# A change to a kernel

A Trainium2 kernel in raw Bass for eight cores. Each change is traced through the code before it is run; then its result is given, and at the end why.

## The inputs

From the reference program:

~~~python
D_MODEL = 1024
BATCH = 1
SEQ = 1024
DEPTH = 2
DEC_BATCH = 8
DEC_SEQ = 4
PAST_LEN = 2048
PAGE_SIZE = 128
D_MIX = D_MODEL
D_A = D_MIX // 2
HEAD_A = 64
N_HEADS_A = D_A // HEAD_A
LORA_W = 64
LORA_A = 64
LORA_G = 128
D_A_PROJ = 3 * D_A + LORA_W + LORA_A + LORA_G
SPLITS_A = (D_A, 2 * D_A, 3 * D_A, 3 * D_A + LORA_W, 3 * D_A + LORA_W + LORA_A)
D_B = D_MIX - D_A
S5_GROUP = 16
N_GROUPS_B = D_B // S5_GROUP
S5_STATE = 64
D_IN_AB = D_A_PROJ + D_B
HEAD_C = 128
HALF_C = HEAD_C // 2
N_HEADS_C = D_MIX // HEAD_C
SCALE_C = HALF_C ** -0.5
Q_BLOCK = 128
D_FF = 4 * D_MODEL
RMS_EPS = 1e-6
GN_EPS = 64e-5
DECAY_SCALE = math.exp(-0.5)
LAMBDA_INIT = 0.8 - 0.6 * math.exp(-0.3 * 1)
NEG_INF = -1e30
F32 = jnp.float32
kernel_name = 'hybrid_rwkv7_s5_diffattn_decoder_step'
~~~

The reference program's inputs, by name, type and shape, before any split over the cores:

~~~text
x_prompt: float32 [1, 1024, 1024]
x_sample: float32 [8, 4, 1024]
state_shift: float32 [8, 1792]
state_wkv: float32 [8, 8, 64, 64]
state_ssm_re: float32 [8, 32, 64]
state_ssm_im: float32 [8, 32, 64]
cache_k: float32 [160, 128, 8, 128]
cache_v: float32 [160, 128, 8, 128]
page_table: int32 [8, 16]
c_prompt: float32 [1, 1024]
c_sample: float32 [8, 1024]
norm_mix: float32 [2, 1024]
norm_mlp: float32 [2, 1024]
norm_f: float32 [1024]
w_ada: float32 [2, 1024, 6144]
b_ada: float32 [2, 6144]
w_out: float32 [2, 1024, 1024]
w_up: float32 [2, 1024, 4096]
w_down: float32 [2, 4096, 1024]
w_in_ab: float32 [1024, 2304]
rwkv_mu: float32 [1792]
rwkv_w0: float32 [512]
rwkv_w_up: float32 [64, 512]
rwkv_a0: float32 [512]
rwkv_a_up: float32 [64, 512]
rwkv_g_up: float32 [128, 512]
rwkv_k_k: float32 [512]
rwkv_k_a: float32 [512]
rwkv_r_k: float32 [8, 64]
rwkv_lnx_w: float32 [512]
rwkv_lnx_b: float32 [512]
s5_lam_re: float32 [32, 64]
s5_lam_im: float32 [32, 64]
s5_log_dt: float32 [32]
s5_b_re: float32 [32, 64, 16]
s5_b_im: float32 [32, 64, 16]
s5_c_re: float32 [32, 16, 64]
s5_c_im: float32 [32, 16, 64]
s5_d: float32 [32, 16]
s5_w_glu: float32 [512, 512]
s5_b_glu: float32 [512]
diff_w_qkv: float32 [1024, 3072]
diff_lq1: float32 [64]
diff_lk1: float32 [64]
diff_lq2: float32 [64]
diff_lk2: float32 [64]
diff_subln: float32 [128]
~~~

## The kernel

This version passes the check below. Parts that the changes do not touch are left out, as marked.

~~~python
import math
from contextlib import ExitStack
import numpy as np
import concourse.bass as bass
from concourse import mybir
F32 = mybir.dt.float32
I32 = mybir.dt.int32
F32R = mybir.dt.float32r
ALU = mybir.AluOpType
ACT = mybir.ActivationFunctionType
AX = mybir.AxisListType
P = 128
D = 1024
KT = D // P
CORES = 8
TP, NB, TS = 1024, 1, 4
# ... lines 17 to 25 left out
N_PAIR = 4
ZT = 14
C64 = 64
# ... lines 29 to 35 left out
EPS, GN_EPS = 1e-6, 64e-5
# ... lines 37 to 42 left out
KK_MIN, KK_SCALE = 1e-24, 2.0 ** 40
# ... lines 44 to 46 left out
for _name, _rows in (("norm_mix", 16), ("norm_mlp", 16), ("norm_f", 8), ("rwkv_mu", 14), ("rwkv_w0", 4),
                     ("rwkv_a0", 4), ("rwkv_k_k", 4), ("rwkv_k_a", 4), ("rwkv_r_k", 4), ("rwkv_lnx_w", 4),
                     ("rwkv_lnx_b", 4), ("s5_b_glu", 4), ("diff_subln", 1)):
    VEC[_name] = (sum(n for _, n in VEC.values()), _rows)
N_VEC = sum(n for _, n in VEC.values())
# ... lines 52 to 56 left out
AT_U = AT_IN + 1 + 2 * N_PAIR + ADA_S5[0] - ADA_FIRST
# ... lines 58 to 67 left out
def ada_batch(j):
    first = ADA_FIRST + j * ADA_PAIR
    return range(first, first + ADA_PAIR if j < N_PAIR - 1 else ADA_S5[0])
def pair_order():
    yield from (("rk", 0), ("v", 0))
    for j in range(N_PAIR):
        if j + 1 < N_PAIR:
# ... lines 75 to 94 left out
    before = [i for i in range(n) if slot_of(i) == slot_of(n)]
# ... lines 96 to 114 left out
    items = ada[:ADA_FIRST] + dense(w_in, 0, 1536, 1)
    for kind, n in pair_order():
        items.append({"rk": [(w_in, n * P, P), (w_in, 512 + n * P, P)], "v": [(w_in, 1024 + n * P, P)]}.get(kind) or ada[n])
    items += dense(w_in, 0, 1792, 2) + [ada[n] for n in ADA_S5] + [[(w["s5_w_glu"], 0, 512)]]
    items += dense(w["w_out"][0], 0, 0, 4) + grouped_mlp(0)
    items += dense(w["diff_w_qkv"], 0, 1024, 8) + dense(w["diff_w_qkv"], 0, 0, 4)
    items += dense(w["w_out"][1], 0, 0, 4) + mlp(1)
    assert len(items) == N_ITEMS
    return items
KIND = {step: kind for kind, steps in {
    "start": "step masks gain keep consts cond_sig silu vecs_turned cond_turned condT lam_dots lam_exps xin_turned xin_copied "
             "mod_sums mod_copied mod_turned mod_biased",
    "norm": "squares ssq sq_added std h_ready h_scaled h_hi y_hi y_split",
    "split": "w_hi w_split split_used hid_sq hid_hi",
# ... lines 129 to 137 stand in the diff
             "level_copied level_p2 rhs_ready xy xy_copied zq zt_first zt_ready q_first rw_free o_read "
             "states_turned states_copied",
    "state": "state state_new",
    "s5": "shift_turned shout_ready u_done u_copied s5_turned crow_turned crow_copied ut_turned ut_copied toeplitz by_used etx_turned rotated tm_made us_turned us_saved ut_zero "
          "etx_copied ety_turned ety_copied left h_states y_done gelu_done y_turned y_copied s5_states_turned "
          "sfin_rows d_rows dt_exp angles s5_funcs powers input_powers glu_sig glu_used",
    "attend": "v_done v_copied qs_saved k_turned scores scores_free row_max probs pt_turned pt_copied o_done "
              "o_copied",
    "sample": "qpad_zero qpad s_new page_turned page_copied page_scored page_used s_max s_exp s_coef pts_done "
              "pts_copied os_ready os_copied os_turned os_done o_sq o_std o_normed",
    "own": "x_own h_own k_own v_own q_own own_done own_free own_squares own_summed own_std own_x own_h own_hidden own_relu",
}.items() for step in steps.split()}
class Ledger:
    def __init__(self, nc, ctx, known):
# ... lines 152 to 157 left out
    def sig(self, engine, *steps, by=1):
        name = f"{engine}_{KIND.get(steps[0][0], steps[0][0])}"
        self.count[name] = self.count.get(name, 0) + by
        for step in steps:
            self.at[step] = (name, self.count[name])
        return self.sem(name), by
    def when(self, *step):
        if self.known is None:
            return self.sem("first_build"), 1
        name, value = self.known[step]
        return self.sem(name), value
    def own(self, engine, step):
        name = f"{engine}_{KIND.get(step[0], step[0])}"
        return self.sem(name), self.count[name]
class Region:
    def __init__(self, buf, size):
        self.buf, self.size, self.at = buf, size, 0
    def take(self, *shape, parts=P):
        n = int(np.prod(shape))
# ... lines 177 to 179 left out
        if len(shape) == 1:
            return ap
        names = " ".join(f"d{i}" for i in range(len(shape)))
        return ap.rearrange(f"p ({names}) -> p {names}", **{f"d{i}": s for i, s in enumerate(shape)})
def mid(ap, n):
    return ap.unsqueeze(1).to_broadcast([ap.shape[0], n, ap.shape[1]])
def rep(ap, n):
    return ap.unsqueeze(len(ap.shape)).to_broadcast(list(ap.shape) + [n])
def smp(ap):
    return ap[:, TP:T].rearrange("p (b q) -> p b q", q=TS)
S5_ROWS = ("LOGDT", "LI", "DT", "AR", "AI", "MAG8", "FR", "FI", "C1", "S1", "A4R", "A4I", "P8C", "P8S", "LR", "DC",
           "TH", "W1", "W2", "W3", "W4")
U64, UI64, U16, NUI64, L16, L32, L64 = range(7)
U4, UI4, U4B, NUI4, L4 = range(5)
U_HALF = L8 + 1
U_UNITS = 2 * U_HALF
N_TILE, N_STAGE, TILE_LAG = TP // P, 13, 7
N_ALL = N_PAIR * N_TILE
# ... lines 198 to 204 stand in the diff
        old = (n - 1, i + TILE_LAG) if 0 < n <= N_ALL and i + TILE_LAG < N_STAGE else None
        new = (n, i) if 0 <= n < N_ALL else None
        prep = (n + 1, i) if n + 1 < N_ALL else None
        g, t = divmod(s - N_STAGE, TILE_LAG)
        post = (g, t) if 0 <= g < N_ALL and t < N_POST else None
        step = s - SAMPLE_FIRST if 0 <= s - SAMPLE_FIRST < SAMPLE_STEPS else None
        yield s, old, new, prep, post, step
def fill_plan():
    plan, period = {}, TILE_LAG * N_TILE
    for j in range(N_PAIR - 1):
        first, last = (period * j if j else -TILE_LAG), period * (j + 1) - TILE_LAG
        steps = [("z", j + 1, *divmod(i, KT)) for i in range(3 * len(CHUNKS) * KT)]
        for s in range(first, last):
            plan[s] = steps[len(steps) * (s - first) // (last - first):len(steps) * (s + 1 - first) // (last - first)]
# ... lines 219 to 221 left out
    for i, n in enumerate(ada_batch(N_PAIR - 1)):
        s = period * (N_PAIR - 1) + 3 * i + 1
# ... lines 224 to 226 left out
def fill_banks():
    bank, before, last, u = {}, {}, {6: None, 7: None}, 0
    for s in sorted(PLAN):
        for kind, x, n, k in PLAN[s]:
# ... lines 231 to 233 left out
            b = 6 if kind == "ada" and x in ada_batch(N_PAIR - 1) else 6 + u % 2
# ... lines 235 to 242 left out
def place(g):
    j, k = divmod(g, N_TILE)
    return j, k, slice(k * P, k * P + P)
def sets_before_scan():
    yield from (("z", 0), ("z", 1), ("z", 2), ("lw", 0), ("la", 0), ("z", 3), ("lw", 1), ("la", 1), ("z", 4))
    for j in range(2, N_PAIR):
        yield from (("lw", j), ("la", j))
class Memory:
    def __init__(self, nc, ctx):
        def sb(name, shape, dt=F32):
            return ctx.enter_context(nc.sbuf_tensor(name, shape, dt))
# ... lines 254 to 275 left out
        self.msk4 = sb("msk4", [N16, 5, N16])
# ... lines 277 to 287 left out
        self.xo = sb("x_own", [P, KT, TO])[:, :, :]
# ... lines 289 to 293 left out
        self.eps = sb("eps", [P, 4])
        self.banks = ctx.enter_context(nc.psum_tensor("banks", [P, 8, 512], F32))
# ... lines 296 to 316 left out
        self.BON, self.QO = r.take(4, P), r.take(2, P)
        self.Lc, self.E2, self.Am, self.SQ, self.RK = (r.take(P) for _ in range(5))
        self.rowm = r.take(P)
        self.LWA = self.xbuf.rearrange("p (i j t) -> p i j t", i=2, j=N_PAIR)
# ... lines 321 to 324 left out
        self.SF = r.take(N_PAIR, C64)
        self.fewZ, self.few_row = r.take(N_PAIR, 3, TS), r.take(N16)
        self.few_lc, self.few_e2, self.few_sq, self.few_rk, self.few_rn, self.few_kn, self.few_bon, self.few_qo, self.few_rv = (
            r.take(N16) for _ in range(9))
        self.few_e1 = r.take(N_PAIR, TS + 1)
        self.RN, self.KN, self.SQo, self.RV = (r.take(P) for _ in range(4))
        assert r.at <= 3072
        r.at = 3072
        self.G3 = r.take(2, 2, 3, C64)
        self.few_kr, self.few_ka, self.few_kb = (r.take(2, N16) for _ in range(3))
        self.few_kah = r.take(2, 2, N16)
        self.few_zt, self.few_qt, self.few_v = r.take(N16), r.take(N16), r.take(N16)
        self.few_pw, self.few_ff = r.take(2, N16, parts=N16), r.take(2, N16, parts=N16)
        self.nc_vector = nc.vector
        xo = self.xo.rearrange("p k t -> p (k t)")
        self.SOUT = xo[0:C64, 0:1024].rearrange("p (i c) -> p i c", i=2)
        self.few_rows = self.msk4[:, 1, TS - 1:N16:TS]
        self.half = xo[:, 1024:1026]
        self.kac = xo[:, 1026:1030]
        r = Region(self.Z[:, 0, :, :].rearrange("p i t -> p (i t)"), 3 * T)
        self.fewM = r.take(4, P, parts=N16)
        self.fewKB = r.take(2, N_PAIR, P, parts=N16)
        self.fewRHS, self.fewXY = r.take(2, 2, C64, parts=N16), r.take(2, 2, C64, parts=N16)
        self.few_s, self.few_s1, self.few_tt = (r.take(N_PAIR, C64) for _ in range(3))
        self.fewG, self.fewG3 = r.take(2, 4, N16, parts=N16), r.take(2, N16, parts=N16)
        r = Region(self.xbuf, KT * T)
        self.U = r.take(N_G, L8, G_CH)
        self.yT = r.take(4, T)
        r = Region(work, WORK)
        self.UsA = r.take(N_G, TS, G_CH, parts=NB)
        self.Us4 = r.take(N_G * G_CH, parts=NS)
        self.PWR, self.PWI = r.take(N_G, L8), r.take(N_G, L8)
        self.RPR, self.RPI = r.take(N_G, L8 - 1), r.take(N_G, L8 - 1)
        self.EC, self.ES = r.take(N_G, 17), r.take(N_G, 17)
        self.FC, self.FS = r.take(N_G, 8), r.take(N_G, 8)
        r.at = 6144
        self.BX, self.BY, self.CX, self.CY = (r.take(N_G, G_CH) for _ in range(4))
# ... lines 362 to 381 left out
        self.ETy, self.G1, self.G2, self.q3 = (r.take(8, P) for _ in range(4))
# ... lines 383 to 411 left out
        self.g_m, self.g_f, self.gn, self.sf = (r.take(KT, TO) for _ in range(4))
# ... lines 413 to 434 left out
        led = Ledger(nc, ctx, known)
# ... lines 436 to 443 left out
def sync_program(nc, block, led, m, a, o):
    sig, when = led.sig, led.when
    @block.sync
    def _(sp):
        stream = weight_stream(a)
        def weights(first, last):
            for n in range(first, last):
# ... lines 451 to 455 left out
                for src, c0, cols in stream[n]:
                    kt = src.shape[0] // P
# ... lines 458 to 475 left out
def gpsimd_program(nc, block, led, m, a, o):
    sig, when = led.sig, led.when
    @block.gpsimd
    def _(pool):
        def do(ins, *steps):
            steps = steps or (("step",),)
            ins.then_inc(*sig("pool", *steps))
            pool.wait_ge(*led.own("pool", steps[0]))
# ... lines 484 to 494 left out
        def block_diagonal(ap, n):
            blocks = ap.shape[1] // n
# ... lines 497 to 499 left out
            sel(v, ALU.is_ge, 0, [[-n, blocks], [0, n]], 1)
            sel(v, ALU.is_ge, n - 1, [[n, blocks], [0, n]], -1)
        block_diagonal(m.bd1[:, :], C64)
        for mk, n, kind in ([(m.msk[:, i, :], n, kind) for i, n, kind in
                             ((U16, 16, "u"), (U64, 64, "u"), (UI64, 64, "ui"), (L16, 16, "l"),
                              (L32, 32, "l"), (L64, 64, "l"))] +
                            [(m.msk4[:, i, :], 4, kind) for i, kind in ((U4, "u"), (UI4, "ui"), (U4B, "u"), (L4, "l"))]):
            cols = mk.shape[1]
            block_diagonal(mk, n)
            if kind == "u":
                sel(mk, ALU.is_gt, 0, [[1, cols]], -1)
            elif kind == "ui":
                sel(mk, ALU.is_ge, 0, [[1, cols]], -1)
            else:
                sel(mk, ALU.is_gt, 0, [[-1, cols]], 1)
# ... lines 515 to 523 stand in the diff
        for h in range(2):
            dma(m.s5rows[0:32, 0, 64 * h:64 * h + 64], a["s5_lam_re"], ("s5_in",))
            dma(m.s5rows[0:32, 1, 64 * h:64 * h + 64], a["s5_lam_im"], ("s5_in",))
            hs = slice(64 * h, 64 * h + 64)
            for dst, src in ((m.BX, ("s5_b_re", "s5_b_im")[h]), (m.BY, ("s5_b_im", "s5_b_re")[h])):
                dma(dst[hs, :, :], a[src].rearrange("g p n -> p g n"), ("s5_in",))
        dma(m.c["LOGDT"], a["s5_log_dt"].rearrange("(o g) -> o g", o=1).to_broadcast([P, N_G]), ("s5_in",))
        dma(m.s5rows[0:32, 2, 0:16], a["s5_d"], ("s5_in",))
        pool.wait_ge(*when("states_copied"))
        dma(o["p_wkv"][0].rearrange("h v k -> v h k"), m.SOUT[:, 0, :].rearrange("p (h k) -> p h k", k=C64), ("sout_out",))
        pool.wait_ge(*when("shout_ready"))
        dma(o["p_shift"], m.shout[0:1, :], ("shift_out",))
        dma(o["s_shift"], m.shout[1:ND, :], ("shift_out",))
        for i in range(4):
# ... lines 538 to 586 left out
def tensor_program(nc, block, led, m):
    sig, when = led.sig, led.when
    banks = m.banks
    @block.tensor
    def _(pe):
        def mm(out, lhsT, rhs, start=True, stop=True):
            return nc.tensor.matmul(out, lhsT, rhs, start=start, stop=stop)
        def tr(out, in_):
            k = in_.shape[0]
# ... lines 596 to 758 left out
        for s, old, new, prep, post, step in slots():
# ... lines 760 to 762 left out
            tensor_rwkv_around(pe, led, m, mm, s % TILE_LAG, prep, post)
# ... lines 764 to 767 left out
        for j in range(N_PAIR):
# ... lines 769 to 929 left out
def tensor_rwkv_stage(pe, led, m, mm, tr, g, stage):
    sig, when = led.sig, led.when
    j, _, cols = place(g)
    banks, p = m.banks, g % 2
    a, b, c = 4, 2 * p, 2 * p + 1
    FF, FT, PW, TM, XY, KR, KA, KB = m.FF, m.FT, m.PW, m.TM, m.XY, m.KR[:, g % 3, :, :], m.KA[:, p, :, :], m.KB[:, p, :, :]
# ... lines 936 to 939 left out
    def cell(bank, ch, i, n=1):
# ... lines 941 to 995 left out
    elif stage in (S_L1, S_M1):
# ... lines 997 to 1006 left out
    elif stage in (S_L2, S_M2):
# ... lines 1008 to 1039 left out
    else:
        ch = stage - S_C0
        bank, k = (a, b)[ch], g % N_TILE
# ... lines 1043 to 1053 left out
def tensor_rwkv_around(pe, led, m, mm, i, prep, post):
    sig, when = led.sig, led.when
    around, g, q = m.banks[:, 5, :], prep and prep[0], post and post[0]
    def sums(at, lhs, rhs, step):
        mm(around[:, at * P:at * P + P], lhs, rhs).then_inc(*sig("pe", step))
    if i == 1:
        if post:
            pe.wait_ge(*when("qo_sq", q))
            sums(1, m.bd1[:, :], m.SQo, ("var_sum", q))
        if prep:
# ... lines 1064 to 1067 left out
    elif i == 3:
        if post:
            pe.wait_ge(*when("var_read", q))
        if prep:
            pe.wait_ge(*when("kk_clamped", g))
            sums(2, m.bd1[:, :], m.RK, ("bonus_sum", g))
        if post:
            j, _, cols = place(q)
            sums(3, m.lorw[:, 1, j * P:j * P + P], m.sgd[:, cols], ("gate_sum", q))
    elif i == TILE_LAG - 1 and post:
        pe.wait_ge(*when("rw_free", q))
        sums(0, m.bd1[:, :], m.QO[:, q % 2, :], ("mean_sum", q))
def tensor_few(pe, led, m, mm, tr, step):
    sig, when = led.sig, led.when
    bank = m.banks[:, 7, :]
    rows = m.banks[0:N16, 7, :]
    halves = (slice(0, C64), slice(C64, P))
    A_KK, A_RK, D_T, A_RB = range(4)
    units = [(j, h, hs) for j in range(N_PAIR) for h, hs in enumerate(halves)]
    if step == 1:
# ... lines 1088 to 1090 left out
        mm(bank[:, 0:N16], m.bd1[:, :], m.few_sq)
        mm(bank[:, N16:2 * N16], m.bd1[:, :], m.few_rk)
        for j in range(N_PAIR):
# ... lines 1094 to 1107 left out
    elif step == 9:
        pe.wait_ge(*when("few_masked"))
        for h in range(2):
            mm(rows[:, h * N16:h * N16 + N16], m.fewG[:, h, D_T, :], m.fewG3[:, h, :])
            last = mm(rows[:, 64 + h * C64:64 + h * C64 + C64], m.fewG[:, h, A_KK, :], m.fewM[:, 2, halves[h]])
        last.then_inc(*sig("pe", ("few_d2",)))
    elif step == 11:
        pe.wait_ge(*when("few_d2_copied"))
        for h in range(2):
            last = mm(rows[:, h * N16:h * N16 + N16], m.few_pw[:, h, :], m.few_ff[:, h, :])
        last.then_inc(*sig("pe", ("few_d4",)))
    elif step == 13:
        pe.wait_ge(*when("few_f"))
        for h in range(2):
            last = mm(rows[:, h * P:h * P + P], m.few_ff[:, h, :], m.fewRHS[:, h, :, :])
        last.then_inc(*sig("pe", ("few_xy",)))
    elif step == 15:
        pe.wait_ge(*when("few_xy_copied"))
# ... lines 1126 to 1131 left out
        last.then_inc(*sig("pe", ("few_zq",)))
    elif step == 17:
        pe.wait_ge(*when("few_zq_copied"))
        for j, h, hs in units:
            out = bank[hs, j * C64:j * C64 + C64]
            mm(out, m.fewKB[:, 0, j, hs], m.fewM[:, 2, hs], True, False)
            mm(out, m.fewKB[:, 1, j, hs], m.fewXY[:, 1, h, :], False, True)
        for j, h, hs in units:
            last = mm(bank[hs, 256 + j * TS:256 + j * TS + TS], m.few_s[hs, j, :], m.few_zt[hs, j * TS:j * TS + TS])
        last.then_inc(*sig("pe", ("few_du",)))
    elif step == 19:
        pe.wait_ge(*when("few_du_copied"))
        for j, h, hs in units:
            mm(bank[hs, j * C64:j * C64 + C64], m.few_tt[hs, j, :], m.few_s[hs, j, :])
        mm(bank[:, 256:256 + N16], m.bd1[:, :], m.few_qo).then_inc(*sig("pe", ("few_state",)))
    elif step == 21:
        pe.wait_ge(*when("few_square"))
        mm(bank[:, 0:N16], m.bd1[:, :], m.few_sq)
# ... lines 1150 to 1156 stand in the diff
        last.then_inc(*sig("pe", ("few_out",)))
def tensor_s5(pe, led, m, mm, tr, ada):
    sig, when = led.sig, led.when
    banks = m.banks
    def groups(q):
        return [(gg, 8 * q + gg, (gg % 2) * 256) for gg in range(8)]
    def turn_inputs(q):
        if q:
            pe.wait_ge(*when("rotated", q - 1))
        for gg, g, c0 in groups(q):
            last = tr(banks[:, gg // 2, c0:c0 + P], m.U[:, g, :, :].rearrange("p j n -> p (j n)"))
        last.then_inc(*sig("pe", ("ut_turned", q)))
    def toeplitz(q):
        if q:
            pe.wait_ge(*when("by_used", q - 1))
        pe.wait_ge(*when("powers", q))
        for gg, g, _ in groups(q):
# ... lines 1174 to 1200 left out
    def outputs(q):
# ... lines 1202 to 1204 left out
        for gg, g, _ in groups(q):
# ... lines 1206 to 1251 left out
    sig, when = led.sig, led.when
    banks = m.banks
# ... lines 1254 to 1320 left out
def vector_program(nc, block, led, m):
    sig, when = led.sig, led.when
    banks, v = m.banks, nc.vector
    vec = m.vec
    @block.vector
    def _(ve):
        def do(ins, *steps):
            steps = steps or (("step",),)
            ins.then_inc(*sig("vector", *steps))
            ve.wait_ge(*led.own("vector", steps[0]))
        def tt(out, x, y, op, *steps):
            do(v.tensor_tensor(out, x, y, op), *steps)
        def ts(out, x, s1, o1, s2=None, o2=None, steps=()):
            do(v.tensor_scalar(out, x, s1, None, o1) if o2 is None else v.tensor_scalar(out, x, s1, s2, o1, o2), *steps)
        def stt(out, x, s, y, o1, o2, *steps):
# ... lines 1336 to 1345 left out
        V_ = dict(ve=ve, do=do, tt=tt, ts=ts, stt=stt, cp=cp, red=red)
# ... lines 1347 to 1422 left out
        do(v.memset(m.few_row[:, 0:N16:TS], 0.0))
# ... lines 1424 to 1428 left out
        ts(m.kac, m.vecT[:, r:r + N_PAIR], -1.0, ALU.mult, 1.0, ALU.add, steps=[("vecs_made",)])
        def z_mixed(n, c, bank, *steps):
# ... lines 1431 to 1433 left out
            def add(t, cnt, src, *done):
                stt(Z[:, t:t + cnt], src, mu, Z[:, t:t + cnt], ALU.mult, ALU.add, *done)
# ... lines 1436 to 1456 left out
        for s, old, new, prep, post, step in slots():
            for tile in (old, new):
                if tile:
                    vector_rwkv_stage(led, m, V_, *tile)
            if prep:
                vector_rwkv_prep(led, m, V_, *prep)
            if post:
                vector_rwkv_post(led, m, V_, *post)
            if step is not None:
                vector_few(led, m, V_, step)
            fill(late)
            late = PLAN.get(s, ())
        vector_s5(nc, led, m, V_)
# ... lines 1470 to 1482 left out
        def residual_tile(k, gate):
# ... lines 1484 to 1487 left out
            stt(two, banks[:, s:s + 2, 0:CH], gate[:, 0:1], two, ALU.mult, ALU.add)
            stt(x[:, 2 * CH:TP], banks[:, s + 2, 0:TAIL], gate[:, 0:1], x[:, 2 * CH:TP], ALU.mult, ALU.add)
            return n, x[:, TP:T], banks[:, s + 2, TAIL:TAIL + NS], gate[:, 1:2]
        def residual(n, x, ps, gate, *steps):
            stt(x, ps, gate, x, ALU.mult, ALU.add, ("set_free", n), *steps)
# ... lines 1493 to 1503 left out
        def hidden_square(g, t):
            n, _ = next_set()
# ... lines 1506 to 1537 left out
        for _ in range(8):
            next_set()
        def own_rows(dst, block, n, *steps):
            ts(dst, block(0), m.core[:, 1:2], ALU.mult)
            for c in range(1, n):
                stt(dst, block(c), m.core[:, 1 + c:2 + c], dst, ALU.mult, ALU.add, *(steps if c == n - 1 else []))
# ... lines 1544 to 1547 left out
        own_columns(m.xo, m.xT, ("x_own",))
        cp(m.rstd_own[:, OWN:TO], m.rstd[:, TP:T])
        own_rows(m.rstd_own[:, 0:OWN], lambda c: m.rstd[:, c * OWN:c * OWN + OWN], CORES)
        tt(m.ho, m.xo, mid(m.rstd_own, KT), ALU.mult)
# ... lines 1552 to 1564 left out
        for s in range(H_C + 1):
# ... lines 1566 to 1572 left out
            if s >= 1:
# ... lines 1574 to 1578 left out
                stt(P0, P1, st[:, 8:9], P0, ALU.mult, ALU.add, ("probs", s - 1))
        vector_sample_attention(nc, led, m, V_)
# ... lines 1581 to 1586 left out
        stt(m.oo, m.oo, m.st[:, 0, 0:1], m.ro, ALU.mult, ALU.mult, ("o_normed",))
        n_own = [4]
        def own_residual(gate, step):
            for k in range(4):
# ... lines 1591 to 1596 left out
                tt(m.xo[:, ks, :], m.xo[:, ks, :], m.sqo[:, ks, :], ALU.add, *([("own_x", step)] if k == 3 else []))
        def own_norm(step):
            rstd = m.ro[:, 0, :]
            ve.wait_ge(*when("own_std", step))
            tt(m.ho, m.xo, mid(rstd, KT), ALU.mult)
# ... lines 1602 to 1619 left out
def masked_grams(m, tt, stt, p, full, single, g):
    F = m.FF[:, 2 * p:2 * p + 2, :]
    tt(m.G4[:, p, :, :, :], full, m.msk[:, 0:4, 0:C64].unsqueeze(1).to_broadcast([P, 2, 4, C64]), ALU.mult)
    tt(m.G3[:, p, :, :, :], single.unsqueeze(2).to_broadcast([P, 2, 3, C64]),
       m.msk[:, 4:7, 0:C64].unsqueeze(1).to_broadcast([P, 2, 3, C64]), ALU.mult, ("gram_masked", g))
    stt(F, m.G4[:, p, :, 2, :], -1.0, mid(m.eye, 2), ALU.mult, ALU.add, ("f_first", g))
def vector_rwkv_stage(led, m, V_, g, stage):
    ve, do, tt, ts, stt, cp = (V_[x] for x in ("ve", "do", "tt", "ts", "stt", "cp"))
    when, banks, p = led.when, m.banks, g % 2
    j, k, _ = place(g)
    a, b, c = 4, 2 * p, 2 * p + 1
    KR1, QO = m.KR[:, g % 3, 1, :], m.QO[:, p, :]
    us = slice(2 * p, 2 * p + 2)
    F, PW = m.FF[:, us, :], m.PW
    def cells(bank, first=0):
        return banks[:, bank, first * C64:first * C64 + P].rearrange("p (u t) -> p u t", t=C64)
    if stage == S_TM:
        ve.wait_ge(*when("grams", g))
        masked_grams(m, tt, stt, p, banks[:, b:c + 1, 0:256].rearrange("p h (i t) -> p h i t", t=C64),
# ... lines 1639 to 1652 left out
    elif stage in (S_L1, S_M1):
# ... lines 1654 to 1656 left out
    elif stage in (S_L2, S_M2):
# ... lines 1658 to 1665 left out
    elif stage in (S_C0, S_C1):
        ch = stage - S_C0
        q, bank = 2 * k + ch, (a, b)[ch]
        Q, _, D = (m.QTD[:, 2 * p + ch, i, :] for i in range(3))
        if ch == 0:
            ve.wait_ge(*when("q_copied", g))
        stt(m.S1, m.S, m.E1[:, g % 3, ch, C64:C64 + 1], D, ALU.mult, ALU.add)
        ve.wait_ge(*when("state_new", g, ch))
        if q == 2 * N_TILE - 1:
# ... lines 1675 to 1678 left out
        tt(QO[:, ch * C64:ch * C64 + C64], banks[:, bank, 0:C64], Q, ALU.add, ("o_read", g, ch), *([("rw_free", g)] if ch else []))
def vector_rwkv_prep(led, m, V_, g, r):
    ve, do, tt, ts, stt, cp = (V_[x] for x in ("ve", "do", "tt", "ts", "stt", "cp"))
    when, around, p, M = led.when, m.banks[:, 5, :], g % 2, ALU.mult
# ... lines 1683 to 1691 left out
    elif r == 1:
        ve.wait_ge(*when("prep_am", g))
        tt(KA[:, 0, :], m.Am, Zk, M)
        stt(m.RK, Zr, m.vec("rwkv_r_k", j), KA[:, 0, :], M, M, ("rk_ready", g))
    elif r == 2:
        ve.wait_ge(*when("kk_sum", g))
        ts(m.RN, around[:, 0:P], KK_MIN, ALU.max, steps=[("kk_clamped", g)])
        ve.wait_ge(*when("e_l", g))
        tt(chunks(KR[:, 1, :]), chunks(Zr), E1[:, :, 1:C64 + 1], M)
    elif r == 4:
        ve.wait_ge(*when("kk_norm", g))
        stt(m.KN, Zk, m.vec("rwkv_k_k", j), m.RN, M, M)
        tt(KA[:, 1, :], m.KN, m.LWA[:, 1, j, cols], M)
        tt(chunks(KR[:, 0, :]), chunks(m.KN), E1[:, :, 0:C64], M)
        ve.wait_ge(*when("bonus_sum", g))
        tt(m.BON[:, g % 4, :], around[:, 2 * P:3 * P], Zv, M, ("bon", g))
    elif r == 5:
        tt(KA, KA, mid(m.E2, 2), M)
# ... lines 1710 to 1726 stand in the diff
def vector_few(led, m, V_, step):
    ve, do, tt, ts, stt, cp = (V_[x] for x in ("ve", "do", "tt", "ts", "stt", "cp"))
    when, M, A = led.when, ALU.mult, ALU.add
    bank, rows = m.banks[:, 7, :], m.banks[0:N16, 7, :]
    halves = (slice(0, C64), slice(C64, P))
    def z(i):
        return m.fewZ[:, :, i, :]
    def four(ap):
        return ap.rearrange("p (j t) -> p j t", j=N_PAIR)
    def per_pair(name):
        r = VEC[name][0]
        return rep(m.vecT[:, r:r + N_PAIR], TS)
    LW, LA = m.LWA[:, 0, :, TP:T], m.LWA[:, 1, :, TP:T]
    E1 = m.few_e1
    if step == 0:
        cp(four(m.few_e2), LW)
        do(m.nc_vector.tensor_tensor_scan(m.few_lc, m.few_row, m.few_e2, 0.0, M, A))
        tt(four(m.few_kn), z(1), per_pair("rwkv_k_k"), M)
        tt(m.few_sq, m.few_kn, m.few_kn, M)
        ts(four(m.few_rn), LA, -1.0, A)
        tt(four(m.few_rn), four(m.few_rn), per_pair("rwkv_k_a"), M)
        stt(four(m.few_ka[:, 0, :]), four(m.few_rn), 1.0, z(1), A, M)
        tt(four(m.few_rk), z(0), four(m.few_ka[:, 0, :]), M)
        tt(four(m.few_rk), four(m.few_rk), per_pair("rwkv_r_k"), M)
        cp(four(m.few_v), z(2), ("few_lc",))
    elif step == 2:
        ve.wait_ge(*when("few_sums"))
        ts(m.few_rn, bank[:, 0:N16], KK_MIN, ALU.max, steps=[("few_clamped",)])
# ... lines 1755 to 1760 stand in the diff
        tt(four(m.few_kr[:, 1, :]), z(0), E1[:, :, 1:TS + 1], M)
        tt(four(m.few_ka[:, 1, :]), four(m.few_kn), LA, M)
        tt(m.few_ka, m.few_ka, mid(m.few_e2, 2), M)
        wc = E1[:, :, TS:TS + 1].unsqueeze(1).to_broadcast([P, 2, N_PAIR, TS])
        tt(m.few_kb.rearrange("p i (j t) -> p i j t", j=N_PAIR), m.few_ka.rearrange("p i (j t) -> p i j t", j=N_PAIR), wc, M)
        for h in range(2):
            ts(m.few_kah[:, h, :, :], m.few_ka, m.half[:, h:h + 1], M, steps=[("few_ready",)] if h else ())
    elif step == 6:
        ve.wait_ge(*when("few_turned"))
        cp(m.fewM, rows.rearrange("p (i c) -> p i c", i=4), ("few_copied",))
        cp(m.fewRHS[:, :, 0, :], m.fewM[:, 3, :].rearrange("p (h v) -> p h v", h=2))
        rows_of = m.few_rows.unsqueeze(2).to_broadcast([N16, N_PAIR, P])
        for i in range(2):
            tt(m.fewKB[:, i, :, :], mid(m.fewM[:, i, :], N_PAIR), rows_of, M)
    elif step == 8:
        ve.wait_ge(*when("few_grams"))
        full = rows[:, 0:160].rearrange("p (h x) -> p h x", h=2)
        tt(m.fewG, full[:, :, 0:64].rearrange("p h (i t) -> p h i t", i=4),
           m.msk4[:, 0:4, :].unsqueeze(1).to_broadcast([N16, 2, 4, N16]), M)
        tt(m.fewG3, full[:, :, 64:80], mid(m.msk4[:, 4, :], 2), M)
        stt(m.few_ff, m.fewG[:, :, 2, :], -1.0, mid(m.ident[0:N16, 0:N16], 2), M, A, ("few_masked",))
    elif step == 10:
        ve.wait_ge(*when("few_d2"))
        cp(m.few_pw, rows[:, 0:2 * N16].rearrange("p (h t) -> p h t", h=2))
        cp(m.fewRHS[:, :, 1, :], rows[:, 64:64 + P].rearrange("p (h v) -> p h v", h=2), ("few_d2_copied",))
    elif step == 12:
        ve.wait_ge(*when("few_d4"))
        tt(m.few_ff, m.few_ff, rows[:, 0:2 * N16].rearrange("p (h t) -> p h t", h=2), A, ("few_f",))
    elif step == 14:
        ve.wait_ge(*when("few_xy"))
        ts(m.fewXY, rows[:, 0:256].rearrange("p (h i v) -> p i h v", h=2, i=2), -1.0, M, steps=[("few_xy_copied",)])
    elif step == 16:
        ve.wait_ge(*when("few_zq"))
        for h, hs in enumerate(halves):
            tt(m.few_zt[hs, :], m.few_kr[hs, 1, :], bank[hs, h * N16:h * N16 + N16], A)
            cp(m.few_qt[hs, :], bank[hs, 32 + h * N16:32 + h * N16 + N16])
        cp(m.few_tt, bank[:, 64:64 + N_PAIR * C64].rearrange("p (j v) -> p j v", j=N_PAIR), ("few_zq_copied",))
    elif step == 18:
        tt(m.few_s1, m.few_s, E1[:, :, TS:TS + 1].to_broadcast([P, N_PAIR, C64]), M)
        ve.wait_ge(*when("few_du"))
        tt(m.few_s1, m.few_s1, bank[:, 0:N_PAIR * C64].rearrange("p (j v) -> p j v", j=N_PAIR), A)
        tt(m.few_qo, bank[:, 256:256 + N16], m.few_qt, A, ("few_du_copied",))
    elif step == 20:
        ve.wait_ge(*when("few_state"))
# ... lines 1805 to 1818 stand in the diff
    when = led.when
    ve, do, tt, ts, stt, cp = (V_[x] for x in ("ve", "do", "tt", "ts", "stt", "cp"))
    banks, v = m.banks, nc.vector
    A, S, M = ALU.add, ALU.subtract, ALU.mult
    LI, DT, AR, AI, MAG8, FR, FI, C1, S1, A4R, A4I, P8C, P8S, LR, DC, TH, W1, W2, W3, W4 = (
        m.c[name] for name in S5_ROWS[1:])
    ve.wait_ge(*when("s5_in"))
    rows = m.s5rows
    for jj in range(1, L8):
        cp(rows[0:32, 2, jj * 16:jj * 16 + 16], rows[0:32, 2, 0:16], *([("d_rows",)] if jj == 7 else []))
    ts(m.BY[64:128, :, :], m.BY[64:128, :, :], -1.0, M)
    ve.wait_ge(*when("s5_turned"))
    cp(LR, banks[:, 6, 0:32])
    cp(LI, banks[:, 6, 32:64])
# ... lines 1833 to 1836 left out
    ts(W2, TH, 1.0 / (2 * math.pi), M, ROUND, A)
    ts(W2, W2, ROUND, S)
    stt(TH, W2, -TWO_PI_HI, TH, M, A)
    stt(TH, W2, -TWO_PI_LO, TH, M, A)
    ts(W3, TH, PI_IN, ALU.min, -PI_IN, ALU.max)
    ts(W4, W3, math.pi / 2, A)
    ts(W2, W4, math.pi, ALU.is_gt, -2 * math.pi, M)
    tt(W4, W4, W2, A)
# ... lines 1845 to 1850 left out
    tt(W2, W2, W3, A)
    do(v.reciprocal(W2, W2))
    ts(W3, AR, -1.0, A)
    tt(FR, W3, LR, M)
    tt(W4, AI, LI, M)
    tt(FR, FR, W4, A)
# ... lines 1857 to 1869 left out
    tt(m.BY, m.BY, t2, A)
    cp(m.BX, t1)
    tmp8 = m.q3.rearrange("p g c -> p (g c)")[:, 0:N_G * 8].rearrange("p (g i) -> p g i", g=N_G)
    def double(R, I, first, n, count):
# ... lines 1874 to 1880 left out
        tt(I[:, :, dst], I[:, :, dst], t, A)
# ... lines 1882 to 1891 left out
    for _ in range(3):
# ... lines 1893 to 1896 left out
        tt(P8S, W4, W4, A)
# ... lines 1898 to 1915 left out
    def over(ap, n):
        return ap.unsqueeze(2).to_broadcast([P, 8, n, G_CH])
    def input_powers(q):
# ... lines 1919 to 1927 left out
        tt(m.ABy[:, :, lo, :], m.ABy[:, :, lo, :], t, A)
        cp(m.ABx[:, :, 7, :], m.BX[:, gs, :])
        cp(m.ABy[:, :, 7, :], m.BY[:, gs, :], ("input_powers", q))
    def rotations(q):
# ... lines 1932 to 1940 left out
        tt(s, s, t, A)
# ... lines 1942 to 1959 left out
    for q in range(4):
# ... lines 1961 to 1964 left out
        for gg in range(8):
            g = 8 * q + gg
            stt(m.Tm[:, gg, :], m.ident[:, :], DC[:, g:g + 1], banks[:, 4 + gg // 4, (gg % 4) * P:(gg % 4) * P + P], M, A,
# ... lines 1968 to 1978 left out
        tt(m.G1, m.G1, m.q3, A)
# ... lines 1980 to 1983 left out
        tt(t, t, bx[:, :, P + NB:UW], A, ("rotated", q))
        tt(u, m.h0[:, 1, :, gs].rearrange("p b g -> p g b"), rep(A4I[:, gs], NB), M)
        tt(m.h4[:, :, gs].rearrange("p b g -> p g b"), t, u, S)
        for gg in range(8):
            g = 8 * q + gg
            mag = MAG8[:, g:g + 1].to_broadcast([P, NC8])
            for G in (m.G1, m.G2):
                do(v.tensor_tensor_scan(G[:, gg, :], mag, G[:, gg, :], 0.0, M, A))
# ... lines 1992 to 1997 left out
def vector_sample_attention(nc, led, m, V_):
    when = led.when
    ve, do, tt, ts, stt, cp, red = (V_[x] for x in ("ve", "do", "tt", "ts", "stt", "cp", "red"))
    banks, v, ident = m.banks, nc.vector, m.ident
# ... lines 2002 to 2066 left out
def scalar_program(nc, block, led, m, a):
    sig, when = led.sig, led.when
    banks, vec = m.banks, m.vec
    @block.scalar
    def _(ac):
        def do(ins, *steps):
            steps = steps or (("step",),)
            ins.then_inc(*sig("scalar", *steps))
            ac.wait_ge(*led.own("scalar", steps[0]))
        def act(out, x, f, *steps, bias=0.0, scale=1.0, accum=None):
            kw = {"accum_out": accum} if accum is not None else {}
            do(nc.scalar.activation(out, x, f, bias=bias, scale=scale, **kw), *steps)
# ... lines 2079 to 2087 left out
        for name, (r, n) in VEC.items():
            src = a[name]
            if len(src.shape) == 2:
# ... lines 2091 to 2099 left out
        load(m.pt[:, :], a["page_table"].to_broadcast([P, N_PAGES]), ("params_in",))
        load(m.core[:, :], a["core"].rearrange("(o c) -> o c", o=1).to_broadcast([P, 1 + CORES]), ("params_in",))
# ... lines 2102 to 2109 left out
        act(m.lam[0:1, 2:4], m.lam[0:1, 0:2], ACT.Exp, ("lam_exps",))
        def bias_rows(n, bank):
            layer, s = n // 24, (n % 24) * 2
            for h in range(2):
                act(m.modT[:, layer, s + h, :], banks[:, bank, 256 + h * 16:256 + h * 16 + ND], ACT.Identity,
                    *([("mod_biased", n)] if h else []), bias=m.bT[:, layer * 48 + s + h:layer * 48 + s + h + 1])
# ... lines 2116 to 2125 left out
        def roots(dst, step, **kw):
            n, s = next_set()
            act(m.eps[:, 3:4], m.eps[:, 0:1], ACT.Ln)
            ac.wait_ge(*when("set_done", n))
            for c, (t0, t1) in enumerate(CHUNKS):
                act(dst[:, t0:t1], banks[:, s + c, 0:t1 - t0], ACT.Ln, *([("set_free", n)] if c == 2 else []), **kw)
            act(dst, dst, ACT.Exp, step, scale=-0.5)
        def squares(layer, w, between=None):
# ... lines 2134 to 2140 left out
            if (layer, w) != (0, 0):
                roots(m.rstd, ("std", (layer, w)), bias=m.eps[:, 0:1])
        squares(0, 0)
        modulation(0, ADA_FIRST)
        roots(m.rstd, ("std", (0, 0)), bias=m.eps[:, 0:1])
        ac.wait_ge(*when("gain", 0, 0))
        for k in range(KT):
            ac.wait_ge(*when("h_scaled", 0, 0, k))
            h, G, sh = m.hT[:, k, :], m.gain[:, 0, 0, k, :], m.modT[:, 0, SH_M + k, :]
            for i, cols in enumerate((slice(0, TP), slice(TP, T))):
                act(h[:, cols], h[:, cols], ACT.Identity,
                    *([("h_ready", 0, 0, k)] + ([("h_ready", 0, 0)] if k == KT - 1 else []) if i else []),
                    bias=sh[:, i:i + 1], scale=G[:, i:i + 1])
        def z_scaled(n, c, bank):
            Z, zi, (t0, t1) = m.zbuf(n), z_block(n), CHUNKS[c]
            if c == 0 and n >= 8:
                ac.wait_ge(*when("prep_done", (n - 8) // 3 * N_TILE + N_TILE - 1))
# ... lines 2158 to 2161 left out
            act(Z[:, t0:t1], banks[:, bank, 0:t1 - t0], ACT.Copy, ("z_scaled", n, c), scale=m.keep[:, zi:zi + 1])
# ... lines 2163 to 2184 left out
        def ada(batch):
            for n in list(batch) + [batch[-1] + 1]:
# ... lines 2187 to 2190 left out
        def decay_row(j, i):
# ... lines 2192 to 2195 left out
            for c, (t0, t1) in enumerate(CHUNKS):
                act(m.LWA[:, i, j, t0:t1], banks[:, s + c, 0:t1 - t0], ACT.Sigmoid,
                    *([("set_free", n), *([("lw_ready", j)] if i else [])] if c == 2 else []),
                    bias=vec(("rwkv_w0", "rwkv_a0")[i], j))
# ... lines 2200 to 2203 left out
            else:
                decay_row(n, int(kind == "la"))
            if (kind, n) == ("z", 1):
                ac.wait_ge(*when("z_ready", 0))
                cp(m.lora[64:128, :], m.Z[64:128, 1, 0, :])
                act(m.lora[0:64, :], m.Z[0:64, 1, 0, :], ACT.Tanh, ("lora_ready",))
                ac.wait_ge(*when("z_ready", 1))
                act(m.sgd, m.Z[:, 1, 1, :], ACT.Sigmoid, ("sg_ready",))
        ac.wait_ge(*when("vecs_made"))
        late = ()
        for s, old, new, prep, post, step in slots():
            for tile in (old, new):
                if tile:
                    scalar_rwkv_stage(ac, led, m, act, cp, *tile)
# ... lines 2218 to 2224 stand in the diff
            late = PLAN.get(s, ())
        ac.wait_ge(*when("states_turned"))
        cp(m.SOUT[:, 0, :], banks[0:C64, 7, :], ("states_copied",))
        ac.wait_ge(*when("shift_turned"))
        ac.wait_ge(*when("rwkv_done"))
        for i, (bank, cnt) in enumerate(((0, 512), (1, 512), (2, 512), (3, 256))):
            cp(m.shout[:, i * 512:i * 512 + cnt], banks[0:ND, bank, 0:cnt], *([("shout_ready",)] if i == 3 else []))
        c = m.c
        def crow(k):
            ac.wait_ge(*when("crow_turned", k))
            src = banks[:, 4 + k % 2, 0:P]
            if k < 8:
                dst, sign = (m.CX, m.CY)[k % 2][:, 8 * (k // 2):8 * (k // 2) + 8, :], (-1.0, 1.0)[k % 2]
                src = src.rearrange("p (g n) -> p g n", n=G_CH)
# ... lines 2239 to 2242 left out
            act(dst[64:128], src[64:128], ACT.Copy, ("crow_copied", k), scale=sign)
        for i in range(U_UNITS):
# ... lines 2245 to 2253 left out
            if i == 5:
                ac.wait_ge(*when("s5_in"))
                act(c["DT"], c["LOGDT"], ACT.Exp, ("dt_exp",))
            if i == 9:
                ac.wait_ge(*when("angles"))
                act(c["MAG8"], c["W1"], ACT.Exp, scale=float(L8))
                act(c["W1"], c["W1"], ACT.Exp)
# ... lines 2261 to 2331 left out
        for ft in range(4):
# ... lines 2333 to 2336 left out
            for c, (t0, t1) in enumerate(CHUNKS):
                act(m.sT[:, t0:t1], banks[:, s + c, 0:t1 - t0], ACT.Sigmoid, *([("glu_sig", ft), ("set_free", n)] if c == 2 else []),
                    bias=vec("s5_b_glu", ft))
# ... lines 2340 to 2342 left out
        def split_norm(layer, w):
            for k in range(KT):
                ac.wait_ge(*when("h_scaled", layer, w, k))
                u, G, sh = m.sq[:, k % 2, :], m.gain[:, layer, w, k, :], m.modT[:, layer, (SH_M, SH_F)[w] + k, :]
                for i, cols in enumerate((slice(0, TP), slice(TP, T))):
                    act(u[:, cols], u[:, cols], ACT.Identity, bias=sh[:, i:i + 1], scale=G[:, i:i + 1])
                cp(m.hhi[:, k, :], u, ("h_hi", layer, w, k))
        ac.wait_ge(*when("s5_out"))
        for _ in range(8):
# ... lines 2352 to 2366 left out
        def down(g):
            for _ in range(KT):
# ... lines 2369 to 2397 left out
        for i in range(4):
            ac.wait_ge(*when("own_done", i))
            act(m.qo[:, 2 * i:2 * i + 2, :], banks[:, i % 4, 0:2 * TO].rearrange("p (h t) -> p h t", h=2), ACT.Copy,
                ("own_free", i), *([("q_own",)] if i == 3 else []), scale=0.125)
# ... lines 2402 to 2405 left out
        for s in range(H_C + 2):
            for c in range(2):
# ... lines 2408 to 2413 left out
                if s < H_C:
# ... lines 2415 to 2417 left out
                    act(m.Pp[:, s % 3, c, :], row, ACT.Exp, ("scores_free", s, c), bias=st[:, 2 + c:3 + c],
# ... lines 2419 to 2427 left out
        act(ro, banks[:, 4:7, 0:KT * TO // 3], ACT.Ln, scale=float(D // P), bias=m.eps[:, 0:1])
        act(ro, ro, ACT.Exp, ("o_std",), scale=-0.5)
        def own_std(step):
            ac.wait_ge(*when("own_x", step))
            act(m.sqo, m.xo, ACT.Square, ("own_squares", step))
            ac.wait_ge(*when("own_summed", step))
            act(m.ro[:, 0, :], banks[:, 4, 0:TO], ACT.Ln, bias=m.eps[:, 0:1])
            act(m.ro[:, 0, :], m.ro[:, 0, :], ACT.Exp, ("own_std", step), scale=-0.5)
# ... lines 2436 to 2448 left out
def scalar_rwkv_stage(ac, led, m, act, cp, g, stage):
    when, banks, p = led.when, m.banks, g % 2
# ... lines 2451 to 2469 left out
    elif stage in (S_L1, S_M1):
# ... lines 2471 to 2473 left out
    elif stage == S_XY:
        ac.wait_ge(*when("xy", g))
        act(m.XY[:, p, :, :, :], banks[:, c, 0:256].rearrange("p (h i v) -> p i h v", h=2, i=2), ACT.Copy, ("xy_copied", g), scale=-1.0)
# ... lines 2477 to 2480 left out
        cp(m.QTD[:, 2 * p, :, :], banks[:, b, C64:256].rearrange("p (i t) -> p i t", t=C64), ("q_copied", g))
def scalar_rwkv_prep(ac, led, m, act, g, r):
    when = led.when
    j, k, cols = place(g)
    if r == 0:
        if g:
            ac.wait_ge(*when("prep_done", g - 1))
        c = (k * P + P - 1) // CH
        ac.wait_ge(*(when("z_copied", j, 3 + c) if j else when("z_ready", z_number(0, 1))))
        act(m.SQ, m.Z[:, j % 2, 1, cols], ACT.Square, ("prep_sq", g), scale=m.vec("rwkv_k_k", j))
        act(m.Am, m.LWA[:, 1, j, cols], ACT.Identity, ("prep_am", g), scale=m.vec("rwkv_k_a", j), bias=m.kac[:, j:j + 1])
    elif r == 1:
        ac.wait_ge(*when("prep_lc", g))
        if g >= 3:
# ... lines 2495 to 2517 stand in the diff
    if step == 1:
# ... lines 2519 to 2532 stand in the diff
    for b in range(NB):
        for p in range(N_PAGES):
            e = b * N_PAGES + p
            ac.wait_ge(*when("page_turned", e, 0))
            if e >= 2:
                ac.wait_ge(*when("page_scored", e - 2))
            cp(m.KTp[:, p % 2, 0:4, :], banks[:, 4, :].rearrange("p (h k) -> p h k", h=4), ("page_copied", e, 0))
        ac.wait_ge(*when("s_max", b))
        ss = m.ss
        if b:
            ac.wait_ge(*when("pts_done", b - 1))
        act(m.Ps[:, 0:2048], banks[:, 0:4, :].rearrange("p b k -> p (b k)"), ACT.Exp, bias=ss[:, 3:4],
            accum=ss[:, 4:5])
        act(m.Ps[:, 2048:2048 + NS], m.Sn[:, 0:NS], ACT.Exp, ("s_exp", b), bias=ss[:, 3:4], accum=ss[:, 5:6])
# ... lines 2547 to 2552 left out
def kernel(**inputs):
# ... lines 2554 to 2560 left out
    def build(known):
        nc = bacc.Bacc("TRN2", target_bir_lowering=False, num_devices=CORES)
        a = {k[3:]: nc.dram_tensor(k, v.shape, mybir.dt.from_np(v.dtype), kind="ExternalInput").ap()
# ... lines 2564 to 2566 left out
    _, known = build(None)
    nc, _ = build(known)
    r = run(nc, maps, core_ids=list(range(CORES))).results
# ... lines 2570 to 2575 left out
    return tuple(joined(n) for n, _ in _OUTS)
~~~

## The check

Each version is built for the chip and then run in the instruction-level simulator with its race detector on. The run must end, and the outputs must be finite and agree with the reference within bounds. A version can fail by a data race, a semaphore race, a deadlock, NaN or inf, wrong values, a read of memory that it has not written, or a refusal by the build. The simulator fills memory that was never written with NaN and refuses most reads of bytes that still belong to an earlier tile.

## Change 1, to the kernel above

~~~diff
--- before.py
+++ after.py
@@ -129,9 +129,9 @@
     "tile": "x_tile set_done set_free relu hidden mixed weights_used z_scaled z_ready z_used z_copied",
     "mix_in": "lora_ready sg_ready lw_ready s0_in sout_out rwkv_done vecs_made",
     "prep": "prep_lc prep_sq prep_am e_l rk_ready kk_sum kk_clamped kk_norm bonus_sum bon prep_done",
-    "post": "mean_sum centered qo_sq var_sum var_read gn_std qn_used gate_sum mix_tile",
+    "post": "mean_sum centered qo_sq var_sum var_read gn_std gate_sum mix_tile",
     "few": "few_sums few_lc few_exp few_clamped few_norm few_ready few_turned few_copied few_grams few_masked few_d2 few_d2_copied "
-           "few_d4 few_f few_xy few_xy_copied few_zq few_zq_copied few_du few_du_copied few_state few_square few_var few_std "
+           "few_d4 few_f few_xy few_xy_copied few_zq few_zq_copied few_du few_du_copied few_state few_square few_var few_var_read few_std "
            "few_gate few_mixed few_out few_out_copied",
     "chunk": "tm_turned tm_ready grams f_first gram_masked d2 d2_copied d2_copied_t d4 d4_copied d4_copied_t d8 d8_added "
              "d8_copied f4p f_level level_p1 level_copied_t q_copied "
@@ -198,7 +198,7 @@
 N_POST = 6
 S_TM, S_D2, S_D4, S_D8, S_F, S_L1, S_L2, S_M1, S_M2, S_XY, S_ZQ, S_C0, S_C1 = range(N_STAGE)
 N16 = N_PAIR * TS
-SAMPLE_FIRST, SAMPLE_STEPS = (N_PAIR - 1) * TILE_LAG * N_TILE + 2, 26
+SAMPLE_FIRST, SAMPLE_STEPS = (N_PAIR - 1) * TILE_LAG * N_TILE + 2, 27
 def slots():
     for s in range(-TILE_LAG, TILE_LAG * (N_ALL - 1) + N_STAGE + N_POST):
         n, i = divmod(s, TILE_LAG)
@@ -515,9 +515,25 @@
         do(nc.gpsimd.iota(m.pidx[:, :], [[0, 1]], base=0, channel_multiplier=1, allow_small_or_imprecise_dtypes=True))
         do(nc.gpsimd.memset(m.eps[:, 0:1], EPS))
         do(nc.gpsimd.memset(m.eps[:, 1:2], GN_EPS))
+        do(nc.gpsimd.memset(m.eps[:, 3:4], -0.5))
         do(nc.gpsimd.memset(m.eps[:, 2:3], LN_SCALE / 2), ("masks",))
         pool.wait_ge(*when("h_ready", 0, 0))
         dma(m.SOUT[:, 1, :].rearrange("p (h k) -> p h k", k=C64), a["state_wkv"][0].rearrange("h v k -> v h k"), ("s0_in",))
+        def inverse_root(ap, *steps):
+            do(nc.gpsimd.tensor_tensor(ap, ap, m.eps[:, 3:4].to_broadcast(list(ap.shape)), ALU.pow), *steps)
+        for _, _, _, prep, post, step in slots():
+            if prep and prep[1] == 2:
+                pool.wait_ge(*when("kk_clamped", prep[0]))
+                inverse_root(m.RN, ("kk_norm", prep[0]))
+            if post and post[1] == 3:
+                pool.wait_ge(*when("var_read", post[0]))
+                inverse_root(m.RV, ("gn_std", post[0]))
+            if step == 2:
+                pool.wait_ge(*when("few_clamped"))
+                inverse_root(m.few_rn, ("few_norm",))
+            if step == 22:
+                pool.wait_ge(*when("few_var_read"))
+                inverse_root(m.few_rv, ("few_std",))
         pool.wait_ge(*when("few_out_copied"))
         dma(o["s_wkv"][0].rearrange("h v k -> v h k"), m.SOUT[:, 1, :].rearrange("p (h k) -> p h k", k=C64), ("sout_out",))
         pool.wait_ge(*when("rwkv_done"))
@@ -1150,7 +1166,7 @@
         for j in range(N_PAIR):
             last = mm(bank[:, N16 + j * TS:N16 + j * TS + TS], m.lorw[:, 1, j * P:j * P + P], m.sgd[:, TP:T])
         last.then_inc(*sig("pe", ("few_var",)))
-    elif step == 24:
+    elif step == 25:
         pe.wait_ge(*when("few_mixed"))
         for j in range(N_PAIR):
             last = tr(bank[0:C64, j * P:j * P + P], m.few_s1[:, j, :])
@@ -1710,17 +1726,19 @@
         tt(KB.rearrange("p i (c t) -> p i c t", c=2), KA.rearrange("p i (c t) -> p i c t", c=2),
            E1[:, :, C64:C64 + 1].unsqueeze(1).to_broadcast([P, 2, 2, C64]), M, ("prep_done", g))
 def vector_rwkv_post(led, m, V_, g, t):
-    ve, tt, stt = (V_[x] for x in ("ve", "tt", "stt"))
+    ve, tt, ts, stt = (V_[x] for x in ("ve", "tt", "ts", "stt"))
     when, around, QO = led.when, m.banks[:, 5, :], m.QO[:, g % 2, :]
     j, _, cols = place(g)
     if t == 1:
         ve.wait_ge(*when("mean_sum", g))
         stt(QO, around[:, 0:P], -1.0 / C64, QO, ALU.mult, ALU.add, ("centered", g))
-    elif t == 4:
+    elif t == 3:
+        ve.wait_ge(*when("var_sum", g))
+        ts(m.RV, around[:, P:2 * P], 1.0 / C64, ALU.mult, GN_EPS, ALU.add, steps=[("var_read", g)])
+    elif t == 5:
         ve.wait_ge(*when("gn_std", g))
-        tt(QO, QO, m.RV, ALU.mult, ("qn_used", g))
+        tt(QO, QO, m.RV, ALU.mult)
         stt(QO, QO, m.vec("rwkv_lnx_w", j), m.BON[:, g % 4, :], ALU.mult, ALU.add)
-    elif t == 5:
         ve.wait_ge(*when("gate_sum", g))
         stt(m.mT[:, j, cols], QO, m.vec("rwkv_lnx_b", j), around[:, 3 * P:4 * P], ALU.add, ALU.mult, ("mix_tile", g),
             *([("rwkv_done",)] if g == N_ALL - 1 else []))
@@ -1755,6 +1773,7 @@
         tt(m.few_bon, bank[:, N16:2 * N16], m.few_v, M)
         cp(m.few_s, bank[:, 64:64 + N_PAIR * C64].rearrange("p (j v) -> p j v", j=N_PAIR))
     elif step == 4:
+        ve.wait_ge(*when("few_exp"))
         ve.wait_ge(*when("few_norm"))
         tt(m.few_kn, m.few_kn, m.few_rn, M)
         tt(four(m.few_kr[:, 0, :]), four(m.few_kn), E1[:, :, 0:TS], M)
@@ -1805,14 +1824,17 @@
         tt(m.few_s1, m.few_s1, bank[:, 0:N_PAIR * C64].rearrange("p (j v) -> p j v", j=N_PAIR), A)
         stt(m.few_qo, bank[:, 256:256 + N16], -1.0 / C64, m.few_qo, M, A)
         tt(m.few_sq, m.few_qo, m.few_qo, M, ("few_square",))
-    elif step == 23:
+    elif step == 22:
+        ve.wait_ge(*when("few_var"))
+        ts(m.few_rv, bank[:, 0:N16], 1.0 / C64, M, GN_EPS, A, steps=[("few_var_read",)])
+    elif step == 24:
         ve.wait_ge(*when("few_std"))
         tt(m.few_qo, m.few_qo, m.few_rv, M)
         tt(four(m.few_qo), four(m.few_qo), per_pair("rwkv_lnx_w"), M)
         tt(four(m.few_qo), four(m.few_qo), per_pair("rwkv_lnx_b"), A)
         tt(m.few_qo, m.few_qo, m.few_bon, A)
         tt(m.mT[:, 0:N_PAIR, TP:T], four(m.few_qo), four(bank[:, N16:2 * N16]), M, ("few_mixed",))
-    elif step == 25:
+    elif step == 26:
         ve.wait_ge(*when("few_out"))
         cp(m.SOUT[:, 1, :], bank[0:C64, :], ("few_out_copied",))
 def vector_s5(nc, led, m, V_):
@@ -2218,7 +2240,7 @@
             if prep:
                 scalar_rwkv_prep(ac, led, m, act, *prep)
             if post:
-                scalar_rwkv_post(ac, led, m, act, *post, prep)
+                scalar_rwkv_post(ac, led, m, act, *post)
             if step is not None:
                 scalar_few(ac, led, m, act, step)
             fill(late)
@@ -2495,23 +2517,13 @@
             ac.wait_ge(*when("rw_free", g - 3))
         act(m.E1[:, g % 3, :, 1:C64 + 1], m.Lc.rearrange("p (c t) -> p c t", c=2), ACT.Exp, scale=-DECAY)
         act(m.E2, m.Lc, ACT.Exp, ("e_l", g), scale=DECAY)
-    elif r == 3:
-        ac.wait_ge(*when("kk_clamped", g))
-        act(m.RN, m.RN, ACT.Ln, scale=KK_SCALE)
-        act(m.RN, m.RN, ACT.Exp, ("kk_norm", g), scale=-0.5, bias=m.eps[:, 2:3])
-def scalar_rwkv_post(ac, led, m, act, g, t, prep):
+def scalar_rwkv_post(ac, led, m, act, g, t):
     when = led.when
     if t == 1:
         ac.wait_ge(*when("centered", g))
+        if g:
+            ac.wait_ge(*when("var_sum", g - 1))
         act(m.SQo, m.QO[:, g % 2, :], ACT.Square, ("qo_sq", g))
-    elif t == 3:
-        if prep:
-            ac.wait_ge(*when("kk_clamped", prep[0]))
-        if g:
-            ac.wait_ge(*when("qn_used", g - 1))
-        ac.wait_ge(*when("var_sum", g))
-        act(m.RV, m.banks[:, 5, P:2 * P], ACT.Ln, ("var_read", g), scale=1.0 / C64, bias=m.eps[:, 1:2])
-        act(m.RV, m.RV, ACT.Exp, ("gn_std", g), scale=-0.5)
 def scalar_few(ac, led, m, act, step):
     when, bank = led.when, m.banks[:, 7, :]
     lc = m.few_lc.rearrange("p (j t) -> p j t", j=N_PAIR)
@@ -2519,14 +2531,6 @@
         ac.wait_ge(*when("few_lc"))
         act(m.few_e1[:, :, 1:TS + 1], lc, ACT.Exp, scale=-DECAY)
         act(m.few_e2, m.few_lc, ACT.Exp, ("few_exp",), scale=DECAY)
-    elif step == 3:
-        ac.wait_ge(*when("few_clamped"))
-        act(m.few_rn, m.few_rn, ACT.Ln, scale=KK_SCALE)
-        act(m.few_rn, m.few_rn, ACT.Exp, ("few_norm",), scale=-0.5, bias=m.eps[:, 2:3])
-    elif step == 22:
-        ac.wait_ge(*when("few_var"))
-        act(m.few_rv, bank[:, 0:N16], ACT.Ln, scale=1.0 / C64, bias=m.eps[:, 1:2])
-        act(m.few_rv, m.few_rv, ACT.Exp, ("few_std",), scale=-0.5)
 def scalar_sample_attention(nc, ac, led, m, act, cp):
     when = led.when
     banks = m.banks
~~~

### Trace

1. The hunks, in the diff's order.
- KIND: "qn_used" goes, "few_var_read" joins the "few" group.
- SAMPLE_STEPS goes from 26 to 27.
- gpsimd: memset of `m.eps[:, 3:4]` to -0.5, a helper `inverse_root` using `ALU.pow`, and a slot loop over `m.RN`, `m.RV`, `m.few_rn`, `m.few_rv`.
- tensor_few: the last transposes move from step 24 to 25.
- vector post: a read of bank 5 at t 3 into `m.RV`; the multiply moves from t 4 to t 5.
- vector few: a `few_exp` wait at step 4, a new step 22, and 23/25 become 24/26.
- scalar: `scalar_rwkv_post` loses an argument and its t 3, prep loses r 3, few loses steps 3 and 22; t 1 gains a `var_sum` wait.

2. Slot numbers. Post is `divmod(s - 13, 7)`, so at s = 7n+6 it is (n-1, 0), and t = 3 falls at i = 2, t = 4 at i = 3, t = 5 at i = 4. For g = 0: t 1 is slot 14, t 3 slot 16, t 5 slot 18. For g = 31: t 5 is slot 235, and the loop ends before 7·31+13+6 = 236. The sample runs slots 3·7·8+2 = 170 to 196, inside that range, so step 26 is reached.

3. Does bank 5 now collide? TensorE at i = 1 writes `var_sum` of q, then the kk sum of g. VectorE at i = 2 first handles prep r 2, which waits `kk_sum`, then post t 3, which waits `var_sum`; with a prep present, both writes are finished before either read. At i = 3 the PE waits `var_read` before writing again, and also `kk_clamped` when prep exists. Its next write, `mean_sum` at i = 6, waits `rw_free`, raised by VectorE at i = 5, after the i = 4 reads of bonus and gate in VectorE order, each followed by its own wait. ScalarE no longer touches the bank here. No pair of engines meets.

4. Removed ScalarE waits. The old t 3 waited `kk_clamped`, `qn_used` and `var_sum`. SQo is rewritten at t 1 for g while the PE may still read it for g-1; `ac.wait_ge(*when("var_sum", g - 1))` covers that. `qn_used` guarded RV against a ScalarE write, but RV is now written by VectorE, which is also its last reader and waits on its own instructions. SQ and Am are guarded by `prep_done` of g-1. The removed waits leave nothing open among the printed lines.

5. RN and RV handoffs. VectorE writes RN under `kk_clamped`, GpSimd waits for it, rewrites RN and raises `kk_norm`, and VectorE waits `kk_norm` at r 4. RV goes the same way through `var_read` and `gn_std`. GpSimd's loop visits prep, post, then step, the order in which VectorE produces them: slot 16 needs kk of tile 3 and var of tile 0, both produced in slot 16. No cyclic wait arises. QO[g%2] is held until slot 7g+18 and overwritten by tile g+2 at slot 7g+25.

6. The sample chain. Step 21 PE `few_var`; step 22 VectorE reads, raising `few_var_read`; GpSimd raises `few_std`; step 24 multiplies; step 25 turns; step 26 copies out. At step 4 VectorE reads `few_e1` and `few_e2`, whose writer is ScalarE; the old `few_norm` came from ScalarE after `few_exp`, so the new `few_exp` wait restores that order. This chain holds.

7. Legality. The pow operands, RN, RV, few_rn, few_rv and eps, are all SBUF; the Trainium skill's PSUM page says GpSimd cannot touch PSUM, and bank 5 is first moved by VectorE. The second operand is a `[P, 1]` column broadcast along the free dimension. Whether `ALU.pow` is accepted on this engine, the Trainium skill does not say; no printed line refuses it.

8. Who writes the exponent before its first read? GpSimd writes `m.eps[:, 3:4]` to -0.5 in the setup, ahead of ("masks",). But does anything else own that column, given `self.eps = sb("eps", [P, 4])`? `roots` in the scalar program holds `act(m.eps[:, 3:4], m.eps[:, 0:1], ACT.Ln)`. There, column 3 is a scratch output of a Ln over column 0, whose value is EPS = 1e-6. So a call to `roots` leaves ln(1e-6) = -13.8155 in column 3.

9. Which lands last before the pow? The scalar program calls `roots(m.rstd, ("std", (0, 0)), bias=m.eps[:, 0:1])`, then in the loop over k raises ("h_ready", 0, 0) at k = 7. GpSimd executes `pool.wait_ge(*when("h_ready", 0, 0))` before its slot loop, so the Ln write has completed by the first `inverse_root`. The memset is earlier in program order than that wait. The Ln also reads column 0, filled just before the column 3 memset; what orders ScalarE after the masks is in omitted lines. Even if that order were loose, the printed order that matters, Ln before pow, is fixed by `h_ready`. Nothing printed rewrites -0.5 afterwards.

10. Effect. For prep 0, RN = x^-13.8 instead of x^-0.5, with x a sum of 64 squares. At an illustrative x = 20 the intended 0.22 becomes about 1e-18, so KN vanishes and the delta rule's removal term with it. For RV at an illustrative variance of 10, 0.32 becomes about 1.5e-14, so the group-norm output shrinks to the bias and bonus. `few_rn` and `few_rv` take the same exponent. Every tile from 0 to 31 and the sample rows are affected, so the rwkv part of mT is wrong throughout.

11. Finite or not? fp32 overflows at about 3.4e38, which x^-13.8 passes only below roughly 1.6e-3. A variance near zero plus 6.4e-4 would pass it, and an isolated token with variance below about 0.03 could give values whose square overflows in a later norm. Ordinary sums of 64 squares and state outputs built from many tokens stay well above. The input scales are not printed, so infinity is possible while wrong finite values are the usual outcome.

12. Weighing. The bank 5, SQo, RN/RV and sample orderings hold, and no deadlock or race is found. The exponent column overwritten by `roots` is wrong on every schedule. The forecast is wrong values in the rwkv outputs, with inf or NaN as the nearest rival.

Verdict before the run: it gives wrong values (chance of passing: 4 in 100).

### Result

The version produced NaN or inf.

~~~text
NonfiniteError: dt.float32@x_buffer_set:[[8224, 128], [1, 1028]]_acted has 126 nonfinite elements, 0.09575632295719844%
~~~

## Trying a fix

Steps 8 to 10 found it: `roots` leaves ln(EPS) in the exponent column. The 126 nonfinite elements are 0.0958 % of the message's 128 by 1028 activation result. A private column is needed; column 2's printed readers are gone, so it takes -0.5.

~~~diff
--- before.py
+++ after.py
@@ -516,10 +516,9 @@
         do(nc.gpsimd.memset(m.eps[:, 0:1], EPS))
         do(nc.gpsimd.memset(m.eps[:, 1:2], GN_EPS))
-        do(nc.gpsimd.memset(m.eps[:, 3:4], -0.5))
-        do(nc.gpsimd.memset(m.eps[:, 2:3], LN_SCALE / 2), ("masks",))
+        do(nc.gpsimd.memset(m.eps[:, 2:3], -0.5), ("masks",))
         pool.wait_ge(*when("h_ready", 0, 0))
         dma(m.SOUT[:, 1, :].rearrange("p (h k) -> p h k", k=C64), a["state_wkv"][0].rearrange("h v k -> v h k"), ("s0_in",))
         def inverse_root(ap, *steps):
-            do(nc.gpsimd.tensor_tensor(ap, ap, m.eps[:, 3:4].to_broadcast(list(ap.shape)), ALU.pow), *steps)
+            do(nc.gpsimd.tensor_tensor(ap, ap, m.eps[:, 2:3].to_broadcast(list(ap.shape)), ALU.pow), *steps)
         for _, _, _, prep, post, step in slots():
             if prep and prep[1] == 2:
~~~

No printed instruction writes column 2 after its memset, so all four inverse roots use -0.5, and the clamped minimum 1e-24 becomes a finite 1e12. No memory is added. The remaining risks are a reader of the old LN_SCALE / 2 in a left-out line and a second fault in ordering that the nonfinite values hid; the slot orders recounted in the trace hold, so passing is likely. Chance of passing: 86 in 100.

The patched version passed the check.

The run confirms that a -0.5 which survives until the last `pow` cures the fault, and that no left-out line needs the old value of column 2; the patched version was not run on a chip. It gives up only the constant `LN_SCALE / 2`. "A private column is needed" goes too far: column 3 could also be filled after GpSimd's wait for `h_ready`, provided that no `roots` runs between that memset and the last `pow`. The only other printed call of `roots` is inside `squares`, for a norm other than the first, and the lines that make that call are left out.

## Why change 1 failed

The deciding rule comes from the code: a constant must live in bytes that nothing else writes between its memset and its last read. Before the change, the scratch write in `roots` was harmless because no printed line read its column. A chip would be harmed too: `h_ready` orders the `Ln` before the first `pow`, and likely a left-out wait for `("masks",)` orders the memset before the `Ln` (not run).

The trace in hindsight. Steps 8 to 10 reached the cause; the forecast failed at steps 11 and 12. Step 11 named a route to infinity, "values whose square overflows in a later norm", then set it aside with "wrong finite values are the usual outcome", resting on the illustrative bases 20 and 10 of step 10, which no printed line supplies.

With 32 tiles of 128 tokens, each with two heads' sums per token, there are 8192 RV bases and 8192 RN bases, and one base below the overflow bound of 1.6e-3 is enough. The clamp `KK_MIN` of 1e-24 and `GN_EPS` of 64e-5 both lie below that bound, so neither floor excludes inf. For the square to overflow, a result above 1.8e19 suffices, which a base below about 0.04 gives. That was computable beforehand.

Step 9 also erred in saying that only Ln before pow matters: a memset landing between the Ln and the first pow would have restored -0.5. The column 3 memset does precede the one that signals `("masks",)`, but what orders ScalarE after it is left out.

To carry over. When a change parks a constant in a spare column, search every engine's program for a scratch write to that column. If the constant is an exponent, test the corrupted value against the clamps and epsilons at the smallest base, since one overflow decides between wrong values and inf.
